# A change to a kernel

A Trainium2 kernel in raw Bass. Each change is traced through the code before it is run; then its result is given, and at the end why.

## The inputs

From the reference program:

~~~python
D_MODEL = 1024
BATCH = 1
SEQ = 1024
DEPTH = 1
DEC_BATCH = 8
DEC_SEQ = 8
PAST_LEN = 256
PAGE_SIZE = 128
A_PATTERNS = ((128, 1), (512, 4), (2048, 16))
A_GROUPS = 3
A_HEADS = 4
A_HEAD_DIM = 128
A_GROUP_WIDTH = A_HEADS * A_HEAD_DIM
A_WIDTH = A_HEADS * A_HEAD_DIM
B_HEADS = 8
B_KEY_DIM = D_MODEL // B_HEADS
B_VAL_DIM = D_MODEL // B_HEADS
B_KEY_WIDTH = B_HEADS * B_KEY_DIM
B_WIDTH = B_HEADS * B_VAL_DIM
B_CHUNK = 64
C_WINDOWS = (2, 4, 8, 16)
C_GROUPS = 4
C_GROUP_DIM = 128
C_WIDTH = C_GROUPS * C_GROUP_DIM
C_HIST = 15
N_BRANCH = 3
EPS = 1e-6
NEG = -1e30
IN_SPLITS = (A_GROUPS * A_GROUP_WIDTH, A_GROUPS * A_GROUP_WIDTH, A_GROUPS * A_GROUP_WIDTH, A_WIDTH,
             B_KEY_WIDTH, B_KEY_WIDTH, B_WIDTH, B_WIDTH, C_WIDTH, C_WIDTH, N_BRANCH * D_MODEL)
IN_WIDTH = 13312
F32 = jnp.float32
kernel_name = 'hybrid_dilated_hgrn2_pool_decode_step'
_drawn_inputs = setup_inputs
def setup_inputs(seed: int = 0) -> dict:
    key = jax.random.key(seed)
    ks = jax.random.split(key, 24)
    def nrm(k, shape, scale):
        return jax.random.normal(k, shape, F32) * scale
    inp = {}
    inp['x_prompt'] = nrm(ks[0], (BATCH, SEQ, D_MODEL), 1.0)
    inp['x_sample'] = nrm(ks[1], (DEC_BATCH, DEC_SEQ, D_MODEL), 1.0)
    for i, (win, _) in enumerate(A_PATTERNS):
        inp['cache_kv_w%d' % win] = nrm(ks[2 + i], (DEPTH, DEC_BATCH, min(win, PAST_LEN), 2, A_HEADS, A_HEAD_DIM), 1.0)
    inp['state_hgrn'] = nrm(ks[5], (DEPTH, DEC_BATCH, B_HEADS, B_KEY_DIM, B_VAL_DIM), 0.5)
    inp['state_pool'] = nrm(ks[6], (DEPTH, DEC_BATCH, C_HIST, C_WIDTH), 1.0)
    inp['norm_pre'] = 1.0 + nrm(ks[7], (DEPTH, D_MODEL), 0.02)
    inp['norm_post'] = 1.0 + nrm(ks[8], (DEPTH, D_MODEL), 0.02)
    inp['w_in'] = nrm(ks[9], (DEPTH, D_MODEL, IN_WIDTH), D_MODEL ** -0.5)
    inp['hgrn_lb_logits'] = nrm(ks[10], (DEPTH, B_KEY_WIDTH), 0.5)
    inp['hgrn_norm'] = 1.0 + nrm(ks[11], (DEPTH, B_VAL_DIM), 0.02)
    inp['pool_w'] = nrm(ks[12], (DEPTH, C_GROUPS, C_GROUP_DIM, C_GROUP_DIM), C_GROUP_DIM ** -0.5)
    inp['pool_scale'] = 1.0 + nrm(ks[13], (DEPTH, C_WIDTH), 0.1)
    inp['w_br_a'] = nrm(ks[14], (DEPTH, A_WIDTH, D_MODEL), A_WIDTH ** -0.5)
    inp['w_br_b'] = nrm(ks[15], (DEPTH, B_WIDTH, D_MODEL), B_WIDTH ** -0.5)
    inp['w_br_c'] = nrm(ks[16], (DEPTH, C_WIDTH, D_MODEL), C_WIDTH ** -0.5)
    inp['w_out'] = nrm(ks[17], (DEPTH, D_MODEL, D_MODEL), D_MODEL ** -0.5)
    return inp
def setup_inputs(seed=0):
    import zlib
    import numpy as np
    out = dict(_drawn_inputs(seed))
    spreads = {}
    factors = {}
    for name, (base, spread) in spreads.items():
        noise = np.random.default_rng([zlib.crc32(name.encode()), seed]).standard_normal(out[name].shape)
        drawn = base * np.exp(spread * noise) if base else spread * noise
        out[name] = __import__('jax').numpy.asarray(drawn.astype(out[name].dtype))
    for name, factor in factors.items():
        out[name] = (out[name] * factor).astype(out[name].dtype)
    return out
~~~

## The kernel

This version passes the check below. Parts that the changes do not touch are left out, as marked.

~~~python
import concourse.bass as bass
from concourse import mybir
from contextlib import ExitStack
F32 = mybir.dt.float32
F32R = mybir.dt.float32r
I32 = mybir.dt.int32
ALU = mybir.AluOpType
ACT = mybir.ActivationFunctionType
AX = mybir.AxisListType
D = 1024
P = 128
KO = D // P
# ... lines 13 to 15 left out
NT = SEQ + NS
# ... lines 17 to 20 left out
AH, BH, CG, AG = 4, 8, 4, 3
GROUP = AH * P
HIST = 15
WINDOWS = (2, 4, 8, 16)
COL_AQ, COL_AK, COL_AV, COL_AG = 0, 3 * GROUP, 6 * GROUP, 9 * GROUP
COL_BQ = COL_AG + GROUP
COL_BF, COL_BI, COL_BG = COL_BQ + D, COL_BQ + 2 * D, COL_BQ + 3 * D
COL_CU = COL_BG + D
COL_CG = COL_CU + GROUP
COL_MG = COL_CG + GROUP
CHUNKS = ((0, 384), (384, 384), (768, NT - 768))
NCH = len(CHUNKS)
SLOTS = 2
Y_A, Y_C = BH, BH + AH
# ... lines 35 to 74 left out
def build(nc, A, OUT):
    ctx = ExitStack()
    with ctx:
        def sb(name, shape, dt=F32, scope=ctx):
            return scope.enter_context(nc.sbuf_tensor(name, list(shape), dt))
        def sem(name, scope):
            h = lot[0].enter_context(nc.semaphore(name))
            taken.append(h.num)
            return h
        lot, taken = [ExitStack()], []
        def fresh_semaphores():
# ... lines 86 to 97 left out
            lot[0].close()
            lot[0] = ExitStack()
# ... lines 100 to 106 stand in the diff
        psum = ctx.enter_context(nc.psum_tensor("psum", [P, 8, 512], F32))
        ident = sb("ident", (P, P))
# ... lines 109 to 123 left out
        def col(w, at):
            return w[:, :, bass.ds(at, P)]
        def nc_sem(name):
            return ctx.enter_context(nc.semaphore(name))
        class Conveyor:
# ... lines 129 to 132 left out
            def __init__(self, tag, scope, misc_banks, units):
# ... lines 134 to 140 left out
                self.held_sp = sem(f"{tag}_held_sp", scope)
# ... lines 142 to 144 left out
            def load(self, sp, u, s, src):
                sp.wait_ge(self.split_done, u + (self.u0 + 1))
                sp.sem_inc(self.held_sp, 1)
# ... lines 148 to 157 left out
            def project(self, pe, u, s, c, nko, hi, lo, each=None, half=None):
                t0, n = CHUNKS[c]
                if each is None:
# ... lines 161 to 164 left out
                if half is not None:
# ... lines 166 to 171 left out
                for step in steps:
                    w, x, k = step
                    if w is w_hi and each is not None:
                        pe.wait_ge(each[0 if x is hi else 1], k + 1)
                    if w is w_lo and k == 0 and c == 0:
                        pe.wait_ge(self.split_done, u + (1 + SLOTS + self.u0))
                    mm = pe.matmul(psum[:, c, 0:n], w[:, s, k, :], x[:, k, t0:t0 + n],
                                   start=step is first, stop=step is last)
# ... lines 180 to 183 left out
            def empty(self, act, u, c, dst, func, raw=None):
                t0, n = CHUNKS[c]
                self.projected(act, u, c)
                if raw is not None:
                    act.activation(raw[:, t0:t0 + n], psum[:, c, 0:n], ACT.Copy)
                act.activation(dst[:, t0:t0 + n], psum[:, c, 0:n], func).then_inc(self.bank_free, 1)
            def emptied(self, eng, u, c=NCH - 1):
                eng.wait_ge(self.bank_free, u * NCH + (c + 1 + NCH + NCH * self.u0))
# ... lines 192 to 228 left out
        def empty_ext(cv, act, u, c, x):
# ... lines 230 to 233 left out
            else:
                act.activation(x[:, HIST + t0:EXT], psum[:, c, 0:SEQ - t0], ACT.Copy)
                act.activation(samples(x)[:, :, HIST:SEXT],
# ... lines 237 to 243 stand in the diff
            scope = ExitStack()
            with scope:
# ... lines 246 to 282 left out
                raw = [w_raw, flat[2][:, 0:2 * D].rearrange("p (s k m) -> p s k m", s=2, k=KO)]
# ... lines 284 to 296 left out
                copied = sem("g_bank_copied", scope)
                summed = sem("g_bank_summed", scope)
# ... lines 299 to 305 stand in the diff
                def quarter(x, a, b):
                    return x[:, a * HK:(a + 1) * HK, b * HN:(b + 1) * HN]
# ... lines 308 to 315 left out
                def place(n, r):
                    return 7 * n + ORDER.index(r)
# ... lines 318 to 324 left out
                def block_of(n, u, half):
                    return raw[n % 2][:, u, half * HK:(half + 1) * HK, :]
# ... lines 327 to 332 left out
                def by_class(n, x, t0, end):
                    step = (1, 4, 8)[ROWS[(n - GATE_PAIRS) // 2][1]] if n >= GATE_PAIRS else 1
                    return x[:, 0:SEQ].rearrange("p (r m) -> p r m", r=step)[:, :, t0 // step:end // step]
                def in_order(n, x, w):
                    step = (1, 4, 8)[ROWS[(n - GATE_PAIRS) // 2][1]] if n >= GATE_PAIRS else 1
# ... lines 338 to 360 left out
                with nc.Block() as block:
                    @block.sync
                    def _(sp):
# ... lines 364 to 373 left out
                        for dst, src in ((band[:, :], A["c_band"]), (pair[:, :], A["c_pair"]),
                                         (h_norm[:, :], A["hgrn_norm"].rearrange("a p -> p a")),
                                         (p_scale[:, :], A["pool_scale"][0].rearrange("(g p) -> p g", p=P))):
                            sp.dma_start(dst, src, allow_slow_non_contiguous=True).then_inc(const_in, 16)
# ... lines 378 to 380 left out
                        for n in range(PAIRS):
# ... lines 382 to 385 left out
                            if n < GATE_PAIRS:
                                at = COL_MG + (D + 4 * P + 2 * P * n if n < 2 else
                                               2 * P * (n - 2) if n < 6 else 2 * D + 2 * P * (n - 6))
                            else:
                                at = ROWS[(n - GATE_PAIRS) // 2][0] + (n - GATE_PAIRS) % 2 * 2 * P
                            for u in range(2):
                                sp.dma_start(raw[n % 2][:, u, :, :], col(w_in, at + u * P)).then_inc(raw_in[n % 2], 16)
                        weights_ready(sp, 7 * (PAIRS - 1) - 1)
# ... lines 394 to 397 left out
                    def _(pool):
# ... lines 399 to 401 left out
                        for n in range(1, PAIRS):
# ... lines 403 to 410 left out
                        for s in range(SLOTS):
                            pool.wait_ge(done, 14 * PAIRS - 4 + 4 * s)
                            cv.split(pool, SLOTS + s, s, 1, KO)
                    @block.tensor
                    def _(pe):
# ... lines 416 to 437 left out
                        for n in range(PAIRS):
                            for r in ORDER:
                                m = place(n, r)
                                hi, lo, ready = moving(r)
                                if n == 0 and r == 0:
                                    cv.emptied(pe, 1)
                                for j in range(2):
# ... lines 445 to 458 left out
                                    if n == 0 and ready is not None and j == 0:
# ... lines 460 to 464 left out
                                    for at, (w, x, k) in enumerate(steps):
                                        if w is w_lo and k == 0 and j == 0:
                                            weights_ready(pe, m)
                                        if n == 0 and ready is not None and x is lo and k == 0 and j == 0:
# ... lines 469 to 473 left out
                        for c in range(NCH):
                            if c == NCH - 1:
                                pe.wait_ge(copied, 8 * PAIRS)
                            cv.project(pe, SLOTS, 0, c, KO, x_hi, x_lo)
                    @block.scalar
                    def _(act):
# ... lines 480 to 504 left out
                        def copy(dst, n, r, j, func=ACT.Copy):
                            product_done(act, n, r, j)
                            return act.activation(dst, bank(n, r, j), func).then_inc(copied, 1)
# ... lines 508 to 517 left out
                        act.activation(q0[:, 0:t0], q0[:, 0:t0], ACT.Sigmoid).then_inc(closed, 1)
# ... lines 519 to 523 left out
                        act.dma_start(gates_d[0], q0[:, :]).then_inc(first_out, 16)
# ... lines 525 to 532 left out
                        act.dma_start(gates_d[1], q0[:, :]).then_inc(first_out, 16)
# ... lines 534 to 543 left out
                        for n in range(PAIRS):
# ... lines 545 to 550 left out
                            if n < GATE_PAIRS:
                                act.activation(outs[0], outs[0], ACT.Sigmoid).then_inc(closed, 1)
                                act.wait_ge(closed, 2 * n + 2)
                            act.dma_start(gates_d[2 * n + 2], outs[0]).then_inc(out[0], 16)
                            act.wait_ge(summed, 6 * n + 6)
                            if n < GATE_PAIRS:
                                act.activation(outs[1][:, HN:NT], outs[1][:, HN:NT], ACT.Sigmoid).then_inc(closed, 1)
# ... lines 558 to 566 left out
                            act.dma_start(gates_d[2 * n + 3], outs[1]).then_inc(out[1], 16)
# ... lines 568 to 572 left out
                        for r in range(2):
                            act.wait_ge(out[r], 16 * PAIRS)
                    @block.vector
                    def _(dve):
# ... lines 577 to 599 left out
                        def differ(name, dst, x, y, needs):
                            dve.wait_ge(t_full, FULLS[needs])
                            dve.tensor_tensor(dst, x, y, ALU.subtract).then_inc(t_full, 1)
# ... lines 603 to 690 left out
        def prefetch(sp, dsts, srcs, done):
            for dst, src in zip(dsts, srcs):
                sp.dma_start(dst[:, :], src).then_inc(done, 16)
        def final_phase(bufs, gt):
            U_B, U_AC = SLOTS, SLOTS + KO
            UNITS = SLOTS + 3 * KO
            G_B, G_A, G_C = -2, 6, 14
            scope = ExitStack()
            with scope:
# ... lines 700 to 766 left out
                with nc.Block() as block:
                    @block.sync
                    def _(sp):
                        def weights(u):
                            t = (u - U_AC) // 2
                            src = col(w_br["b"], (u - U_B) * P) if u < U_AC else col(w_br["ac"[u % 2]], t * P)
                            cv.load(sp, u, u % 2, src)
# ... lines 774 to 783 left out
                        for t in range(KO):
# ... lines 785 to 791 left out
                            sp.dma_start(gt[t % 2][:, :], gates_d[at]).then_inc(gate_in[t % 2], 16)
# ... lines 793 to 796 left out
                        for t in range(KO):
# ... lines 798 to 807 left out
                            if t == LAST:
                                for s in range(SLOTS):
                                    sp.wait_ge(cv.split_done, UNITS - SLOTS + s + (cv.u0 + 1 + SLOTS))
                                    first_weights(s, 0)
                            sp.wait_ge(a_used, t + 1)
                            if t < LAST:
                                sp.dma_start(gt[0][:, :], gates_d[G_A + t + 1]).then_inc(gate_in[0], 16)
# ... lines 815 to 817 left out
                            if t < LAST:
                                sp.dma_start(mt[:, :], merged_d[t + 1]).then_inc(rows_in, 16)
                                sp.wait_ge(c_used, t + 1)
                                sp.dma_start(gt[1][:, :], gates_d[G_C + t + 1]).then_inc(gate_in[1], 16)
# ... lines 822 to 1072 left out
        def hgrn_phase(ext, p_gate, p_graw, then):
            tag = "b"
            UNITS = 4
            POOL_AT = (COL_CU, COL_CG, COL_CU + P, COL_CU + 2 * P)
            scope = ExitStack()
            with scope:
# ... lines 1079 to 1087 left out
                gate = sb("b_gate", (P, NT), F32, scope)
# ... lines 1089 to 1112 left out
                gate_ready = sem("b_gate_ready", scope)
# ... lines 1114 to 1117 left out
                y_out = sem("b_y_out", scope)
# ... lines 1119 to 1122 left out
                M, MISC = {}, 0
# ... lines 1124 to 1128 left out
                HP = P // 2
# ... lines 1130 to 1141 left out
                with nc.Block() as block:
                    @block.sync
                    def _(sp):
                        for dst, src in ((level[:, :, :], A["c_level"]), (own_row[:, :], A["c_own_row"]),
                                         (own_col[:, :, :], A["c_own_col"])):
                            sp.dma_start(dst, src).then_inc(const_in, 16)
# ... lines 1148 to 1161 left out
                    def _(act):
                        act.sem_inc(stored, 32)
                        act.sem_inc(y_ready, 1)
                        act.sem_inc(y_out, 16)
# ... lines 1166 to 1179 left out
                        def store_y(i):
                            act.wait_ge(y_ready, i + 2)
                            act.dma_start(y_d[bass.ds(i, 1)].rearrange("o p t -> p (o t)"), gate[:, :])\
                                .then_inc(y_out, 16)
# ... lines 1184 to 1188 left out
                        with act.Fori(0, BH - 1) as i:
# ... lines 1190 to 1201 left out
                            act.wait_ge(gate_ready, i + 1)
# ... lines 1203 to 1218 left out
                        act.wait_ge(y_out, 16 * BH + 16)
                    @block.tensor
                    def _(pe):
# ... lines 1222 to 1326 left out
                        for c in range(NCH - 1):
                            cv.project(pe, BH * UNITS + len(POOL_AT), 0, c, KO, x_hi, x_lo)
                    @block.vector
                    def _(dve):
# ... lines 1331 to 1335 left out
                        with dve.Fori(0, BH) as i:
                            ch.loop(i * CHAIN, CHAIN)
                            u, m0 = i * UNITS, i * MISC
                            def take(n):
                                if n > 0:
                                    cv.copied(dve, m0, M[f"p{n}"] - 1)
                                for m, (b0, nb, w) in enumerate(level_uses(n)):
# ... lines 1343 to 1360 left out
                                    for r in range(0, w, HP):
                                        dst = halves(att[r:r + HP, b0:b0 + nb, r:r + HP])
                                        msk = halves(level[r:r + HP, n:n + 1, r:r + HP]).broadcast_to([HP, nb, nx, hf])
                                        src = bank[r:r + HP, 0:nb * HP // 2].rearrange("p (a x m) -> p a x m", a=nb, m=hf)
                                        ins = dve.copy_predicated(dst, msk, src)
# ... lines 1366 to 1386 left out
                            def rows_to(dst, m):
                                for q, (b0, nb) in enumerate(spans):
                                    bank = cv.filled(dve, m0, m + q)
                                    w = P if q < 2 else NS
                                    dve.tensor_copy(dst[0:w, b0:b0 + nb, :], bank[0:w, 0:nb * P]
                                                    .rearrange("p (a b) -> p a b", b=P)).then_inc(cv.misc_free, 1)
                            cv.emptied(dve, u)
                            ch.link(dve.tensor_scalar(ff[:, :], f_new[:, :], one_lb[:, bass.ds(i, 1)],
                                                      lb[:, bass.ds(i, 1)], ALU.mult, ALU.add))
# ... lines 1396 to 1411 left out
                            cv.emptied(dve, u + 3)
                            dve.wait_ge(y_out, i * 16 + 16)
                            dve.tensor_tensor(gate[:, :], g_new[:, :], g_raw[:, :], ALU.mult)\
                                .then_inc(gate_ready, 1)
# ... lines 1416 to 1419 left out
                            for t in range(TILES):
                                if t % 4 == 0:
                                    bank = cv.filled(dve, m0, M["ds"] + t // 4)
# ... lines 1423 to 1430 left out
                                if t == 3:
                                    ins.then_inc(cv.misc_free, 1)
                                    cv.copied(dve, m0, M["ds"])
# ... lines 1434 to 1437 left out
                            cv.copied(dve, m0, M["ds"] + 1)
# ... lines 1439 to 1463 left out
                            dve.wait_ge(gate_ready, i + 1)
                            for q, (b0, nb) in enumerate(spans):
# ... lines 1466 to 1468 left out
                                dve.scalar_tensor_tensor(out=gate[:, ts], in0=bank[:, 0:n], scalar=h_norm[:, :],
                                                         in1=gate[:, ts], op0=ALU.mult, op1=ALU.mult)\
                                    .then_inc(cv.misc_free, 1)
                            cv.copied(dve, m0, M["y"] + 2)
# ... lines 1473 to 1479 stand in the diff
            with scope:
                cv = Conveyor("a", scope, (3, 4, 7), AH * UNITS)
# ... lines 1482 to 1484 left out
                gate = sb("a_gate", (P, NT), F32, scope)
                graw = sb("a_gate_raw", (P, NT), F32, scope)
                T_COLS = [[P] + [2 * P] * 7, [P, 2 * P] * 4, [P] * 8]
                T_AT, at = [], 0
                for g in range(AG):
                    row = []
                    for w in T_COLS[g]:
                        row.append(at)
                        at += w
                    T_AT.append(row)
# ... lines 1495 to 1505 left out
                yt = graw
# ... lines 1507 to 1512 left out
                kh = sb("s_k", (P, AG, NS), F32, scope)
# ... lines 1514 to 1549 left out
                y_out = sem("a_y_out", scope)
                chain = sem("a_chain", scope)
                CHAIN = 23
                spans = ((0, 4), (4, 4), (8, 1))
                COLS = [COL_AQ, COL_AK, COL_AQ + GROUP, COL_AK + GROUP, COL_AQ + 2 * GROUP,
# ... lines 1555 to 1564 stand in the diff
                M_P = [37] + [40 + n for n in range(8)]
                V_OUT = 16 * 6
# ... lines 1567 to 1585 left out
                def load_rows(sp, dst, b, which, hd, done):
                    c = [x[b, :, which, hd, :] for x in caches]
                    sp.dma_start(dst[:, 0:1, :], c[0].rearrange("(n p) o e -> p n (o e)", p=P)).then_inc(done, 16)
                    sp.dma_start(dst[:, 1:3, :], c[1].rearrange("(n p) o e -> p n (o e)", p=P)).then_inc(done, 16)
                    sp.dma_start(dst[:, 3, :], c[2].rearrange("(a r) o e -> a r (o e)", r=16)[:, 0:8, :])\
                        .then_inc(done, 16)
                with nc.Block() as block:
                    @block.sync
                    def _(sp):
                        sp.dma_start(mask[:, :], A["c_sample_mask"]).then_inc(mask_in, 16)
                        sp.dma_start(fold[:, :], A["c_fold"]).then_inc(mask_in, 16)
                        def head(h, after):
                            hd = bass.ds(h, 1)
# ... lines 1599 to 1613 stand in the diff
                            sp.wait_ge(krow_ready, h * 6 + 1)
                            sp.sem_inc(cv.held_sp, 1)
                            row(5)
                            weights(7)
                            sp.wait_ge(s_o_done, h + 1)
                            sp.sem_inc(cv.held_sp, 1)
                            keys_in(0)
                            keys_in(1)
                            sp.wait_ge(scores_max, h * AG + 2)
# ... lines 1623 to 1631 stand in the diff
                            d = stat_d[hd]
                            sp.dma_start(d[:, :, 0, :].rearrange("o (n i r) s -> i (o r) n s", n=2, r=4),
# ... lines 1634 to 1638 left out
                            sp.sem_inc(cv.held_sp, 1)
# ... lines 1640 to 1642 left out
                            sp.sem_inc(cv.held_sp, 1)
# ... lines 1644 to 1646 left out
                            sp.sem_inc(cv.held_sp, 1)
# ... lines 1648 to 1652 left out
                            sp.sem_inc(cv.held_sp, 1)
                            cv.copied(sp, h * MISC, M_V[0] + 2)
                            sp.sem_inc(cv.held_sp, 1)
                            for g in range(AG):
                                if g == 2:
                                    cv.copied(sp, h * MISC, M_V[1] + 2)
                                    sp.sem_inc(cv.held_sp, 1)
                                sp.dma_start(spread_w[g], d[g:g + 1, :].broadcast_to([P, SEQ])).then_inc(weights_in[g], 16)
                            cv.load(sp, h * UNITS + (UNITS + 1), 1, after[1])
                        with sp.Fori(0, AH - 1) as h:
                            head(h, [col(w_in, h * P + (P + COLS[j])) for j in range(SLOTS)])
                        head(AH - 1, then)
                    @block.gpsimd
                    def _(pool):
                        with pool.Fori(0, AH) as h:
                            for j in range(UNITS):
                                cv.split(pool, h * UNITS + (SLOTS + j), j % 2, h * (UNITS // 2) + (1 + j // 2), KO)
                    @block.tensor
                    def _(pe):
                        pe.sem_inc(s_o_done, 1)
                        for h in range(AH):
                            u, m0 = h * UNITS, h * MISC
                            def chunk(j, c):
                                cv.project(pe, u + AT[j], AT[j] % 2, c, KO, x_hi, x_lo)
                            def next_head(c):
                                cv.project(pe, u + UNITS, 0, c, KO, x_hi, x_lo)
                            def ready(j):
                                if j in FROM_ROWS:
                                    pe.wait_ge(row_in[j], h * 16 + 16)
                                else:
                                    cv.emptied(pe, u + AT[j])
                            def unit(j):
                                for c in range(NCH):
                                    chunk(j, c)
                            def scores(g):
                                ready(U_Q[g])
                                ready(U_K[g])
                                for n in range(4):
                                    bank = cv.fill(pe, m0, M_S[g] + n)
                                    for c in (2 * n, 2 * n + 1):
                                        w = T_COLS[g][c]
                                        a = (c % 2) * 2 * P
                                        mm = pe.matmul(bank[:, a:a + w], tokens(DST[U_Q[g]], c),
                                                       keys(DST[U_K[g]], g, c), start=True, stop=True)
# ... lines 1697 to 1707 left out
                            def k_rows(g):
                                src, sample = DST[U_K[g]], kh[:, g, :]
# ... lines 1710 to 1720 left out
                            def v_rows(g):
                                ready(U_V[g])
                                src = DST[U_V[g]]
                                rows(src, M_V[g], src[:, SEQ:NT])
# ... lines 1725 to 1734 stand in the diff
                            def keys_t(i):
                                b = ORDER[i]
                                pe.wait_ge(k_in[b], h * 48 + 48)
# ... lines 1738 to 1741 left out
                            def key_scores(i):
# ... lines 1743 to 1751 left out
                                                       skip_group_check=True)
# ... lines 1753 to 1764 stand in the diff
                            v_rows(0)
                            chunk(8, 0)
# ... lines 1767 to 1769 left out
                            chunk(8, 1)
# ... lines 1771 to 1774 left out
                                               start=True, stop=True)
# ... lines 1776 to 1782 stand in the diff
                                mm = pe.transpose(bank[:, n * NS:(n + 1) * NS], sprob[:, n * P:(n + 1) * P],
# ... lines 1784 to 1837 left out
                                                           stop=(c == TILES - 1), skip_group_check=True)
                                return mm
# ... lines 1840 to 1846 stand in the diff
                                values(n - 1)
                            values(N_PT - 1).then_inc(o_done, 1)
                            next_head(1)
                            next_head(2)
                    @block.scalar
                    def _(act):
                        act.sem_inc(y_ready, 1)
                        act.sem_inc(y_out, 16)
                        act.sem_inc(krow_out, 32)
                        act.sem_inc(vrow_out, V_OUT)
                        def head(h, more):
                            u = h * UNITS
                            def diagonal(x):
                                return bass.AP(x.tensor, x.offset, [list(x.ap[0]), [QB + TB, 4], [1, TB]])
                            def chunk(j, c):
                                g = U_Q.index(j) if j in U_Q else U_K.index(j) if j in U_K else U_V.index(j)
                                t0, n = CHUNKS[c]
                                end = min(t0 + n, SEQ)
                                cv.projected(act, u + AT[j], c)
                                ins = act.activation(by_class(DST[j][:, 0:SEQ], g)[:, :, t0 // STEP[g]:end // STEP[g]],
                                                     psum[:, c, 0:end - t0].rearrange("p (m r) -> p r m", r=STEP[g]),
                                                     ACT.Copy)
                                if c == NCH - 1:
                                    new = psum[:, c, SEQ - t0:n]
                                    if j in U_Q:
                                        own_queries(g, new)
                                    ins = act.activation(qh[:, g, :] if j in U_Q else kh[:, g, :] if j in U_K else
                                                         DST[j][:, SEQ:NT], new, ACT.Copy)
                                ins.then_inc(cv.bank_free, 1)
# ... lines 1876 to 1881 left out
                            def sample_of(j):
                                act.wait_ge(row_in[j], h * 16 + 16)
                                new = DST[j][:, SEQ:NT]
                                if j in U_Q:
                                    g = U_Q.index(j)
                                    own_queries(g, new)
                                    return act.activation(qh[:, g, :], new, ACT.Copy)
                                return act.activation(kh[:, U_K.index(j), :], new, ACT.Copy)
                            def unit(j):
                                for c in range(NCH):
                                    chunk(j, c)
# ... lines 1893 to 1900 left out
                            def rows_out(g, which, src, done):
                                o = OUT[("kv128_p", "kv512_p", "kv2048_p")[g]]
                                hd = bass.ds(h, 1)
# ... lines 1904 to 1912 left out
                                act.dma_start(o[0, :, :, which, hd, :].rearrange("b t o e -> (b t) (o e)"),
                                              src[0:NS, TILES, :]).then_inc(done, 16)
# ... lines 1915 to 1921 stand in the diff
                            sample_of(4)
                            sample_of(5).then_inc(sample_ready, 1)
                            exps(1)
# ... lines 1925 to 1932 stand in the diff
                            act.wait_ge(spread, h + 1)
                            act.activation(ex[:, :, :], ex[:, :, :], ACT.Exp).then_inc(group_exp, 1)
                            unit(8)
                            act.wait_ge(krow_ready, h * 6 + 4)
                            rows_out(0, 1, vrow[0], vrow_out)
                            act.wait_ge(s_negmax, h + 1)
# ... lines 1939 to 1946 stand in the diff
                            rows_out(2, 1, vrow[2], vrow_out)
                            if more:
                                cv.empty(act, u + UNITS, 0, q0, ACT.Copy)
                            act.wait_ge(y_ready, h + 2)
                            act.dma_start(y_d[bass.ds(h + Y_A, 1), :, :].rearrange("o p t -> p (o t)"), yt[:, :])\
                                .then_inc(y_out, 16)
                            if more:
                                cv.empty(act, u + UNITS, 1, q0, ACT.Copy)
                        with act.Fori(0, AH - 1) as h:
                            head(h, True)
                        head(AH - 1, False)
                        act.wait_ge(y_out, 16 * AH + 16)
                        act.wait_ge(krow_out, 96 * AH + 32)
                        act.wait_ge(vrow_out, V_OUT * AH + V_OUT)
                    @block.vector
                    def _(dve):
# ... lines 1963 to 1967 left out
                        with dve.Fori(0, AH) as h:
                            ch.loop(h * CHAIN, CHAIN)
                            u, m0 = h * UNITS, h * MISC
# ... lines 1971 to 1998 left out
                            def rows(dst, m):
                                for q, (b0, nb) in enumerate(spans):
                                    bank = cv.filled(dve, m0, m + q)
                                    w = P if q < 2 else NS
                                    dve.tensor_copy(dst[0:w, b0:b0 + nb, :], bank[0:w, 0:nb * P]
# ... lines 2004 to 2080 left out
                                                [:, :, 0:TB], bank[:, n * NS:(n + 1) * NS]
                                                .rearrange("p (b t) -> p b t", t=TB))
# ... lines 2083 to 2089 stand in the diff
                                if n in (0, 4, 7):
                                    dve.wait_ge(weights_in[BLOCKS[n][0][0]], h * 16 + 16)
# ... lines 2092 to 2095 left out
                                if n == 0:
# ... lines 2097 to 2099 left out
                                    dve.tensor_tensor(yt[:, SEQ:NT], bank[:, 0:NS], gate[:, SEQ:NT], ALU.mult)\
# ... lines 2101 to 2103 left out
                            dve.tensor_tensor(yt[:, 0:SEQ], psum[:, 5:7, :].rearrange("p a b -> p (a b)"),
                                              gate[:, 0:SEQ], ALU.mult).then_inc(y_ready, 1)
                            ch.end(AH)
        def pool_phase(ext, gate, graw, ahead, then):
            scope = ExitStack()
            with scope:
                cv = Conveyor("c", scope, (3, 4, 5, 6), 4)
                hist = sb("c_hist", (NB * HIST, GROUP), F32, scope)
                acc = [sb(f"c_sum{i}", (P, EXT + NB * SEXT), F32, scope) for i in range(2)]
                pooled = sb("c_pooled", (P, NT), F32, scope)
                gates = [(gate, graw), (sb("c_gate1", (P, NT), F32, scope), sb("c_gate_raw1", (P, NT), F32, scope))]
# ... lines 2115 to 2117 left out
                last_p = sb("c_last_p", (HIST, GROUP), F32, scope)
                last_s = sb("c_last_s", (NB * HIST, GROUP), F32, scope)
# ... lines 2120 to 2126 left out
                y_out = sem("c_y_out", scope)
# ... lines 2128 to 2130 left out
                MISC = 5
# ... lines 2132 to 2134 left out
                def y_of(g):
                    return yt if g < CG - 1 else graw
                with nc.Block() as block:
                    @block.sync
                    def _(sp):
# ... lines 2140 to 2145 left out
                        cv.copied(sp, (CG - 1) * MISC, 4)
# ... lines 2147 to 2156 left out
                    def _(pe):
                        def mix(g):
                            pe.wait_ge(pooled_ready, g + 1)
                            for q, (t0, n) in enumerate(cols):
                                bank = cv.fill(pe, g * MISC, 1 + q)
                                pe.matmul(bank[:, 0:n], pw[:, g, :], pooled[:, t0:t0 + n], start=True, stop=True)\
                                    .then_inc(cv.misc_done, 1)
                        def last_rows(g):
                            bank = cv.fill(pe, g * MISC, 4)
# ... lines 2166 to 2168 left out
                        def history(g):
                            bank = cv.fill(pe, g * MISC, 0)
# ... lines 2171 to 2185 left out
                    def _(act):
                        def gate_of(g):
                            if g > 1:
                                act.wait_ge(y_ready, g - 1)
                            for c in range(NCH):
                                cv.empty(act, U_GATE[g], c, gates[g % 2][0], ACT.Sigmoid, raw=gates[g % 2][1])
                        def store_y(g):
                            act.wait_ge(y_ready, g + 1)
                            act.dma_start(y_d[Y_C + g], y_of(g)[:, :]).then_inc(y_out if g < CG - 1 else pool_y_out, 16)
# ... lines 2195 to 2203 left out
                        for c in range(NCH - 1):
                            cv.empty(act, CG, c, gate, ACT.Sigmoid)
                        store_y(3)
                        act.wait_ge(y_out, 16 * (CG - 1))
                    @block.vector
                    def _(dve):
# ... lines 2210 to 2214 left out
                        for g, win in enumerate(WINDOWS):
                            x = ext[g % 3]
                            bank = cv.filled(dve, g * MISC, 0)
# ... lines 2218 to 2222 left out
                            cv.copied(dve, g * MISC, 0)
                            if g == 3:
                                cv.emptied(dve, U_CU3)
# ... lines 2226 to 2229 left out
                            while w < win:
                                dst = acc[n % 2]
                                ch.link(dve.tensor_tensor(dst[:, 2 * w - 1:end], src[:, 2 * w - 1:end],
                                                          src[:, w - 1:end - w], ALU.add))
                                src, w, n = dst, 2 * w, n + 1
# ... lines 2235 to 2246 left out
                            if g > 0:
                                cv.emptied(dve, U_GATE[g])
                            sg, raw = gates[g % 2]
                            ch.link(dve.tensor_tensor(sg[:, :], sg[:, :], raw[:, :], ALU.mult))
                            if 0 < g < CG - 1:
                                dve.wait_ge(y_out, 16 * g)
# ... lines 2253 to 2270 left out
        with ExitStack() as kept:
            ext = [sb(f"c_ext{i}", (P, EXT + NB * SEXT), F32, kept) for i in range(3)]
            gate = sb("c_gate", (P, NT), F32, kept)
            graw = sb("c_gate_raw", (P, NT), F32, kept)
# ... lines 2275 to 2292 left out
def kernel(**inputs):
# ... lines 2294 to 2302 left out
    for name, a in constants(np).items():
        arrays["const_" + name] = a
        ins["c_" + name] = nc.dram_tensor("const_" + name, a.shape, mybir.dt.from_np(a.dtype),
                                          kind="ExternalInput").ap()
# ... lines 2307 to 2311 left out
~~~

## The check

Each version is built for the chip and then run in the instruction-level simulator with its race detector on. The run must end, and the outputs must be finite and agree with the reference within bounds. A version can fail by a data race, a semaphore race, a deadlock, NaN or inf, wrong values, a read of memory that it has not written, or a refusal by the build. The simulator fills memory that was never written with NaN and refuses most reads of bytes that still belong to an earlier tile. The race detector takes semaphore waits and drains, with what follows from them, as order. Queue order serves between TensorE's matmuls and transposes, except in the row-tile case below; on another engine it does not order a compute instruction's write after an earlier compute instruction's read, whatever the distance. It also counts as data races, when nothing orders them, two engines on one PSUM bank and 32-partition quadrant, reads included; two matmuls from different row tiles of one tiling mode into one bank and quadrant; and two Pool instructions in which different Q7 cores both read or both write the same 16 partitions, the cores being counted from each operand's start partition. A wait on an engine's compute instruction covers its earlier compute instructions. Most reads of SBUF or PSUM bytes last written under another tensor's name are refused, padding included.

## Change 1, to the kernel above

~~~diff
--- before.py
+++ after.py
@@ -100,7 +100,7 @@
             taken.clear()
         merged_d = nc.dram_tensor("merged_rows", (KO, P, NT), F32, kind="Internal").ap()
         y_d = nc.dram_tensor("branch_outputs", (2 * KO, P, NT), F32, kind="Internal").ap()
-        gates_d = nc.dram_tensor("gate_rows", (38, P, NT), F32, kind="Internal").ap()
+        gates_d = nc.dram_tensor("gate_rows", (46, P, NT), F32, kind="Internal").ap()
         stat_d = nc.dram_tensor("stat_rows", (AH, SEQ, 2, 2), F32, kind="Internal").ap()
         weight_d = nc.dram_tensor("group_weights", (AH, AG, SEQ), F32, kind="Internal").ap()
         pool_y_out = ctx.enter_context(nc.semaphore("pool_y_out"))
@@ -237,7 +237,7 @@
                                psum[:, c, SEQ - t0:n].rearrange("p (b t) -> p b t", t=TB),
                                ACT.Copy).then_inc(cv.bank_free, 1)
         def norm_and_gate_phase(first, then, q0):
-            GATE_PAIRS, PAIRS = 10, 18
+            GATE_PAIRS, PAIRS = 10, 22
             HK, HN, N = KO // 2, NT // 2, NT // 4
             ORDER = (0, 3, 1, 2, 5, 4, 6)
             SHIFT = 7 * PAIRS - 4
@@ -299,7 +299,7 @@
                 closed = sem("g_gates_closed", scope)
                 out = [sem(f"g_out{r}", scope) for r in range(2)]
                 first_out = sem("g_first_out", scope)
-                ROWS = ((COL_AQ + GROUP, 1), (COL_AQ + 2 * GROUP, 2), (COL_AK + 2 * GROUP, 2), (COL_AV, 0),)
+                ROWS = ((COL_AQ + GROUP, 1), (COL_AK + GROUP, 1), (COL_AQ + 2 * GROUP, 2), (COL_AK + 2 * GROUP, 2), (COL_AV, 0), (COL_AG, 0),)
                 FULLS = {"x12": 1, "x11": 2, "t1": 3, "x22": 4, "t2": 5, "t3": 6, "x21": 7, "t4": 8}
                 def rows(t):
                     return P if t < TILES else NS
@@ -1473,7 +1473,7 @@
                             dve.sem_inc(y_ready, 1)
                             ch.end(BH)
         def attention_phase(then, q0):
-            UNITS, MISC = 6, 48
+            UNITS, MISC = 4, 48
             KB = 4
             KW = KB * P + AG * NS
             scope = ExitStack()
@@ -1555,10 +1555,11 @@
                         COL_AK + 2 * GROUP, COL_AV, COL_AV + GROUP, COL_AV + 2 * GROUP, COL_AG]
                 DST = [qk[0], qk[1], qk[2], qk[3], qk[0], qk[1], qk[2], qk[3], qk[0], gate]
                 U_Q, U_K, U_V, U_G = (0, 2, 4), (1, 3, 5), (6, 7, 8), 9
-                FROM_ROWS = (2, 4, 5, 6)
+                FROM_ROWS = (2, 3, 4, 5, 6, 9)
                 HERE = [j for j in range(len(COLS)) if j not in FROM_ROWS]
                 AT = {j: n for n, j in enumerate(HERE)}
                 sample_ready = sem("a_sample_ready", scope)
+                gate_ready = sem("a_gate_ready", scope)
                 row_in = {j: sem(f"a_row_in{j}", scope) for j in FROM_ROWS}
                 M_S, M_K, M_V = (0, 5, 11), (4, 9, 15), (24, 30, 34)
                 M_KT, M_NEW, M_SPT, M_O, M_BACK = [18 + n for n in range(6)] + [27, 28], 29, 33, 38, 39
@@ -1599,15 +1600,16 @@
                             def keys_in(half):
                                 for b in range(4 * half, 4 * half + 4):
                                     load_rows(sp, kv[b], b, 0, hd, k_in[b])
-                            def row(j):
-                                sp.dma_start(DST[j][:, :], gates_d[bass.ds(h + (22 + AH * FROM_ROWS.index(j)), 1), :, :]
+                            def row(j, dst=None):
+                                dst = DST[j] if dst is None else dst
+                                sp.dma_start(dst[:, :], gates_d[bass.ds(h + (22 + AH * FROM_ROWS.index(j)), 1), :, :]
                                              .rearrange("o p t -> p (o t)")).then_inc(row_in[j], 16)
                             def weights(j):
                                 cv.load(sp, h * UNITS + AT[j], AT[j] % 2, col(w_in, h * P + COLS[j]))
                             sp.wait_ge(y_ready, h + 1)
                             sp.sem_inc(cv.held_sp, 1)
                             row(2)
-                            weights(3)
+                            row(3)
                             sp.wait_ge(scores_max, h * AG + 1)
                             sp.sem_inc(cv.held_sp, 1)
                             row(4)
@@ -1623,9 +1625,11 @@
                             sp.sem_inc(cv.held_sp, 1)
                             row(6)
                             weights(8)
+                            sp.wait_ge(y_out, h * 16 + 16)
+                            sp.sem_inc(cv.held_sp, 1)
+                            row(9, graw)
                             for b in range(4):
                                 load_rows(sp, kv[VC[b]], b, 1, hd, v_in[b])
-                            weights(9)
                             cv.load(sp, h * UNITS + UNITS, 0, after[0])
                             sp.wait_ge(exp_done, h * AG + AG)
                             sp.sem_inc(cv.held_sp, 1)
@@ -1725,10 +1729,10 @@
                             unit(1)
                             scores(0)
                             k_rows(0)
-                            unit(3)
+                            chunk(7, 0)
                             scores(1)
                             k_rows(1)
-                            chunk(7, 0)
+                            chunk(7, 1)
                             pe.wait_ge(sample_ready, h + 1)
                             scores(2)
                             k_rows(2)
@@ -1753,12 +1757,11 @@
                                 return mm
                             keys_t(0)
                             keys_t(1)
-                            chunk(7, 1)
+                            chunk(7, 2)
                             pe.wait_ge(y_ready, h + 1)
                             key_scores(0)
                             keys_t(2)
                             keys_t(3)
-                            chunk(7, 2)
                             key_scores(2).then_inc(keys_used, 1)
                             keys_t(4)
                             keys_t(5)
@@ -1776,7 +1779,7 @@
                             mm.then_inc(cv.misc_done, 1)
                             chunk(8, 2)
                             v_rows(1)
-                            unit(9)
+                            next_head(0)
                             pe.wait_ge(s_prob_ready, h + 1)
                             bank = cv.fill(pe, m0, M_SPT, True)
                             for n in range(KB):
@@ -1840,7 +1843,6 @@
                             pe.wait_ge(exp_done, h * AG + AG)
                             turn(0)
                             sample_values()
-                            next_head(0)
                             sample_back()
                             for n in range(1, N_PT):
                                 turn(n)
@@ -1915,7 +1917,7 @@
                             chunk(0, 2)
                             unit(1)
                             sample_of(2)
-                            unit(3)
+                            sample_of(3)
                             exps(0)
                             act.wait_ge(krow_ready, h * 6 + 1)
                             rows_out(0, 0, krow, krow_out)
@@ -1925,8 +1927,8 @@
                             act.wait_ge(krow_ready, h * 6 + 2)
                             rows_out(1, 0, krow, krow_out)
                             chunk(7, 0)
+                            chunk(7, 1)
                             exps(2)
-                            chunk(7, 1)
                             chunk(7, 2)
                             act.wait_ge(krow_ready, h * 6 + 3)
                             rows_out(2, 0, krow, krow_out)
@@ -1939,8 +1941,8 @@
                             act.activation(sprob[:, :], sprob[:, :], ACT.Exp, bias=snm[:, :], scale=SCALE,
                                            accum_out=ssm[:, :]).then_inc(s_exp_done, 1)
                             act.wait_ge(y_out, h * 16 + 16)
-                            for c in range(NCH):
-                                cv.empty(act, u + AT[U_G], c, gate, ACT.Sigmoid, raw=graw)
+                            act.wait_ge(row_in[U_G], h * 16 + 16)
+                            act.activation(gate[:, :], graw[:, :], ACT.Sigmoid).then_inc(gate_ready, 1)
                             act.wait_ge(krow_ready, h * 6 + 5)
                             rows_out(1, 1, vrow[1], vrow_out)
                             act.wait_ge(krow_ready, h * 6 + 6)
@@ -2083,7 +2085,7 @@
                             dve.tensor_copy(spt[:, :, :], bank[0:NS, KB * NS:(KB + AG) * NS]
                                             .rearrange("p (a b) -> p a b", b=NS)).then_inc(cv.misc_free, 1)
                             rows(vrow[2], M_V[2])
-                            cv.emptied(dve, u + AT[U_G])
+                            dve.wait_ge(gate_ready, h + 1)
                             ch.link(dve.tensor_tensor(gate[:, :], gate[:, :], graw[:, :], ALU.mult))
                             for n in range(N_PT):
                                 nb = len(BLOCKS[n])
~~~

### Trace

**Step 1, the hunks.**
- `gates_d` goes from 38 to 46 rows.
- `PAIRS` goes from 18 to 22.
- `ROWS` gains `COL_AK + GROUP` (class 1) and `COL_AG` (class 0).
- Attention `UNITS` goes from 6 to 4.
- `FROM_ROWS` gains 3 and 9, and there is a new semaphore `gate_ready`.
- SP: `row` takes a destination. `row(3)` replaces `weights(3)`. A `y_out` wait and `row(9, graw)` are added, and `weights(9)` goes.
- PE: `unit(3)` goes, the chunks of 7 move (banks 0 to 2), `next_head(0)` takes the place of `unit(9)`, and the later `next_head(0)` goes.
- ACT: `sample_of(3)` replaces `unit(3)` and writes `kh[:, 1, :]`. `chunk(7,1)` moves. One sigmoid from `graw` to `gate` replaces three empties.
- DVE: waits on `gate_ready` in place of `emptied`.

**Step 2, the DRAM rows.** The loop stores at `2 * n + 2` and `2 * n + 3`. The first row pair n=10 writes 22 and 23; n=12 writes 26 and 27; the last, n=21, writes 44 and 45. All lie below 46. `(n - GATE_PAIRS) // 2` ends at 11//2 = 5, the sixth entry of `ROWS`. The reader uses `22 + AH * FROM_ROWS.index(j)`: j=2 at 22, j=3 at 26, j=4 at 30, j=5 at 34, j=6 at 38, j=9 at 42. `ROWS` is ordered AQ1, AK1, AQ2, AK2, AV0, AG, the same order. Class 1 gives step 4 to AK1, and class 0 gives step 1 to AG. The sigmoid in phase one stands under `if n < GATE_PAIRS`, so row 42 holds raw gate values, as the new sigmoid expects.

**Step 3, the weight slots.** `HERE` is [0, 1, 7, 8], so `AT` is 0, 1, 2, 3. In head 0, `weights(7)` loads unit 2 into slot 0 and `weights(8)` unit 3 into slot 1. `after[0]` is unit 4, slot 0, and `after[1]` is unit 5, slot 1. Pool splits `h * 4 + 2 + j` into `j % 2`: units 2, 3, 4, 5 in slots 0, 1, 0, 1. Head 3 ends with units 16 and 17, which match `Conveyor("a", ..., AH * UNITS)` = 16. The printed numbers agree.

**Step 4, can the moved chunks deadlock?** PE needs unit 2 for `chunk(7, 0)` before `scores(1)`. SP issues it after `krow_ready >= h*6+1`, which depends on `k_rows(0)`, earlier on PE. ACT takes `chunk(7, 0)` after `krow_ready >= h*6+2`. PE needs only banks 0 and 1 released by unit 1 for 7,0 and 7,1. `sample_ready` is raised by ACT before `exps(1)`, so it does not depend on `scores(2)`. `next_head(0)` needs bank 0 from `unit(8)`, as `unit(9)` did, and weights that SP loads before its `exp_done` wait. No cycle is visible.

**Step 5, `graw` and `yt`.** `yt = graw`, so can `row(9, graw)` overwrite a row still being stored? SP first waits `y_out >= h*16+16`. At h=0 that is met by `act.sem_inc(y_out, 16)`. At h=1 it needs 32, the store of head 0; at h=3 it needs 64, the stores of heads 0 to 2. Each store follows `y_ready`, which follows the DVE reads of `gate` and `graw` and both writes of `yt`. The Trainium skill's page on DMA says the full 16 means all the data has landed. ACT waits `row_in[U_G] >= h*16+16`, then writes `gate`; DVE waits `gate_ready >= h+1` before multiplying. The next DMA on `row_in[9]` comes only after a later `y_out`, so the count is unambiguous. This closes for the printed users of `graw`.

**Step 6, `qk[3]`.** `row(3)` writes `qk[3]` after `y_ready >= h+1`, when the previous head is finished. ACT overwrites it with `chunk(7, 0)` after `krow_ready >= h*6+2`, that is, after the K rows of group 1 were transposed and copied. It has itself waited for `row_in[3]` in `sample_of(3)`. `tokens` and `keys` in `scores(1)` are guarded by `pe.wait_ge(row_in[j], h * 16 + 16)`.

**Step 7, `kh[:, 1, :]`.** `k_rows(g)` opens with `src, sample = DST[U_K[g]], kh[:, g, :]`. Who writes those 64 columns for g=1? Formerly `chunk(3, 2)` did, with `ins.then_inc(cv.bank_free, 1)` on the `kh` copy itself, and `ready(3)` waited for it through `cv.emptied`. Now ACT does, in `sample_of(3)`, whose returned instruction gets no increment. The first increment that covers it is `sample_of(5).then_inc(sample_ready, 1)` or something within `exps(0)`.

PE now runs `chunk(7, 0)`, `scores(1)`, `k_rows(1)`, `chunk(7, 1)`, and only then `pe.wait_ge(sample_ready, h + 1)`. `ready(3)` takes the branch `row_in[3]`, raised by the load into `qk[3]`. That says nothing about the ACT copy out of `qk[3]`.

**Step 8, is there an indirect order?**
- `chunk(7, 0)` waits at most for unit 1 to leave its banks. On ACT, `unit(1)` comes before `sample_of(2)` and `sample_of(3)`, so this does not cover the copy.
- `k_rows(1)` fills misc numbers 9 and 10. With banks (3, 4, 7), that needs numbers 6 and 7 released, which are score banks of group 1 consumed before the K rows.
- Would DVE need `exps(0)` first? `T_AT` runs on across all groups: 1920 + 1536 + 1024 = 4480 columns. Group 1 therefore has columns of its own and need not wait for group 0's exponentials on that account.
- The single `krow` buffer must wait for `rows_out(0, 0, krow, krow_out)`, which ACT issues after `sample_of(3)`. That holds back DVE's copy of number 9, after the PE transposes have read `kh`, not before them.

The DVE lines for group 1 and the body of `k_rows` are left out, so an edge there cannot be excluded. None is printed.

**Step 9, the first head in time.** At h=0, `row_in[2]` and `row_in[3]` can both reach 16 while ACT is still emptying unit 1 or copying `qh`. PE may then transpose `kh[:, 1, :]` before it is written. At h=1 it may read head 0's samples. The skill's overview says engines run in parallel and synchronise only through semaphores. ACT write against PE read of the same SBUF bytes is unordered by the printed waits.

For comparison, group 2 is safe: `scores(2)` and `k_rows(2)` stand after the `sample_ready` wait, which covers `kh[:, 2, :]`. The copy into `qh[:, 1, :]` is used only in the `M_NEW` matmul, after that wait.

**Step 10, the remaining places.** The `held_sp` total changes, but no printed line waits for an exact value of it. Bank 0, filled early by `next_head(0)`, is apart from misc banks 3, 4, 7 and output banks 5, 6. ACT empties it into `q0` only after `krow_ready >= h*6+6`. `CHAIN` = 23 still holds, since only a wait was exchanged on DVE.

**Step 11, weighing.** Rows, slots, the gate path and the bank order close. The sample columns of K group 1 lost the semaphore that `unit(3)` carried, and the replacement wait stands after `k_rows(1)`. The forecast is a data race on `kh[:, 1, :]` between ACT's `sample_of(3)` and PE's `k_rows(1)`, subject to the left-out DVE lines.

Verdict before the run: it fails with a data race (chance of passing: 24 in 100).

### Result

The version failed with a data race.

~~~text
RaceCondition: Single-core race (core 0)
READ(s_k) without proper synchronization with prior op WRITE(s_k) which is Activation instruction #312, but this READ is only synchronized with Activation instructions through #308.
Prior Instruction I-10283 : ACT Activation wait:S[a_row_in3]>=R[Activation_tmp_10275] out=[dt.float32@s_k_set+64:[[192, 128], [1, 64]]] in=[dt.float32@a_feature3_set+1024:[[1088, 128], [1, 64]], 0, 1, 0] func=ActivationFunctionType.Copy 
Current Instruction I-7732 :  PE Matmult out=[dt.float32@psum_set+2048:[[4096, 64], [1, 128]]] in=[dt.float32@ident_set:[[128, 128], [1, 128]], dt.float32@s_k_set+64:[[192, 128], [1, 64]]] start_tensor_calc=True stop_tensor_calc=True is_transpose=True tile_size=(128, 64) tile_position=(0, 0)  update:S[a_misc_done]++1
~~~

## Trying a fix

Step 7 found this fault. The message's s_k_set+64 is kh[:, 1, :]: Activation #312, waiting on a_row_in3, is the copy of sample_of(3), and the PE transpose of k_rows(1) is ordered only after #308. The existing sample_ready wait covers that copy once placed before k_rows(1).

~~~diff
--- before.py
+++ after.py
@@ -1732,7 +1732,7 @@
                             chunk(7, 0)
                             scores(1)
+                            pe.wait_ge(sample_ready, h + 1)
                             k_rows(1)
                             chunk(7, 1)
-                            pe.wait_ge(sample_ready, h + 1)
                             scores(2)
                             k_rows(2)
~~~

The sample_of(5) increment covers the earlier sample_of(3), so kh[:, 1, :] is ready. krow_ready >= h*6+2 then also orders chunk(7, 2) after ACT's read of the tail of qk[3]. Rows 4 and 5 need only group 0's scores and K rows, so no printed cycle arises, and the count stays one per head. The left-out body of exps and a second race hidden by the first remain the risks; passing is likely. Chance of passing: 79 in 100.

The patched version failed with a data race.

~~~text
RaceCondition: Single-core race (core 0)
WRITE(a_feature2) without proper synchronization with prior op READ(a_feature2) which is Activation instruction #311, but this WRITE is only synchronized with Activation instructions through #308. The current op is SDMA packets on HWDGE queue of SP (qSPDynamicHW) engines 0,1,2,3,4,5,6,7,8,9,10,11,12,13,14,15 (#95 on engine 0).
Prior Instruction I-10281 : ACT Activation out=[dt.float32@s_q_set+64:[[192, 128], [1, 64]]] in=[dt.float32@a_feature2_set+1024:[[1088, 128], [1, 64]], 0, 1, 0] func=ActivationFunctionType.Copy 
[cut]
~~~

### A second try, on top of the first

The first fault is gone; another that it hid now shows. The message is cut after the prior instruction. SP's write to a_feature2 is ordered through Activation #308, but #311 reads its columns 1024 to 1087 into s_q_set+64: sample_of(2) copying qk[2] into qh[:, 1, :]. The overwriting DMA is likely row(6), since DST[6] is also qk[2], after scores_max >= h*AG+2. Replacing unit(3) broke that order: its ACT chunks followed sample_of(2), and scores(1) waited for them; now ready(2) and ready(3) wait only for row DMAs. A repair must put sample_of(2) before row(6). A wait on SP would do, but the sample_ready wait before scores(1) carries the order through scores_max, still covers k_rows(1), and restores it for every reader in scores(1).

~~~diff
--- before.py
+++ after.py
@@ -1731,6 +1731,6 @@
                             k_rows(0)
                             chunk(7, 0)
+                            pe.wait_ge(sample_ready, h + 1)
                             scores(1)
-                            pe.wait_ge(sample_ready, h + 1)
                             k_rows(1)
                             chunk(7, 1)
~~~

sample_ready covers ACT's reads of both row tails, PE then runs scores(1), and scores_max releases row(6) only afterwards. Rows 4 and 5, which sample_ready needs, depend on group 0 alone, so no printed wait closes a cycle, and the increments stay one per head. What remains is exps(0), whose body is left out, and possibly another order that unit(3) carried into DVE or the later gate path. Passing is likelier than not. Chance of passing: 80 in 100.

The patched version passed the check.

The run confirms that a `sample_ready` wait before `scores(1)` closes both races in the simulator; the patched version was not run on a chip. It adds more order than needed: the increment stands on `sample_of(5)`, so PE gives up running `scores(1)` beside `exps(0)`. A semaphore of its own on `sample_of(3)`, awaited before `scores(1)`, would also cover `sample_of(2)`.

## Why change 1 failed

A cross-engine read needs a semaphore path from its write, and a DMA that overwrites a buffer needs one from its last reader when that is another engine; both follow from the check's text. Before the change, `unit(3)` and `cv.emptied` gave PE the first path, and SP the second through `scores_max`. The Trainium skill's overview calls unsynchronised access to the same memory a real hazard, so a chip could transpose unwritten or previous-head samples into the K rows (not run).

The trace in hindsight. The forecast was right, and steps 7 and 8 decided it. One sentence of step 8 is too narrow: `chunk(7, 0)` waits not "at most" for unit 1 to leave its banks but also, in `project`, on `cv.split_done` for the weights that SP loads after `krow_ready >= h*6+1`. The first message shows that this wait does not cover the copy either. Step 8 also puts DVE's copy of number 9 after the transposes have read `kh`. The first message has that transpose writing at `psum_set+2048`, which is bank 4 and so, by that step's own reckoning, number 10. The copy of number 9 is not ordered after it. The conclusion stands: the `krow` wait does not put ACT's write before the read. Step 9 is loose in its timing: `scores(0)` has already waited for unit 1 to be emptied, so the window for the race is ACT's `sample_of` work after it.

Step 8 left open an edge through the left-out DVE lines and the body of `k_rows`; the message settles that none covers the copy. The trace missed the second fault: step 6 followed `qk[3]`, but no step followed `qk[2]`, whose sample columns ACT reads in `sample_of(2)` before a DMA overwrites the buffer. The reasoning of steps 3, 4 and 5 on weight slots, moved chunks and the `graw` load agrees with the patched version passing without touching them.

To carry over. When a unit computed through PSUM is replaced by a row loaded by DMA, check every buffer derived from it, here the sample copy in `kh`: the DMA's semaphore covers the loaded row, and the derived copy needs an increment that covers it, awaited directly or through other waits before its first reader on another engine. Check also what else the removed unit's semaphore ordered, here the read of `qk[2]` before its next load.
